# A change to a kernel

A Trainium2 kernel in raw Bass. Each change is traced through the code before it is run; then its result is given, and at the end why.

## The inputs

From the reference program:

~~~python
D_MODEL = 1024
BATCH = 1
SEQ = 2048
DEPTH = 1
CTX_LEN = 256
GRID_W = 64
D_MIX = D_MODEL
HEAD_DIM = 64
D_POOL = D_MIX // 4
D_RWKV = (D_MIX - D_POOL) // 2
D_HGRN = D_MIX - D_POOL - D_RWKV
POOL_WINDOWS = (2, 4, 8, 16)
N_POOL_GROUPS = len(POOL_WINDOWS)
POOL_GROUP = D_POOL // N_POOL_GROUPS
H_RWKV = D_RWKV // HEAD_DIM
H_HGRN = D_HGRN // HEAD_DIM
LORA_W = 64
LORA_A = 64
N_DIR = 2
HGRN_CHUNK = 32
D_RWKV_IN = 3 * D_RWKV + N_DIR * (LORA_W + LORA_A)
D_IN = D_POOL + D_RWKV_IN + 2 * D_HGRN + N_DIR * D_HGRN + D_MIX
ALPHA = float((2 * DEPTH) ** 0.25)
BETA = float((8 * DEPTH) ** -0.25)
LN_EPS = 1e-5
GN_EPS = 64e-5
RMS_EPS = 1e-6
DEPTH_2 = 2
INNER = D_MODEL
A_WIDTH = INNER // 2
B_WIDTH = INNER - A_WIDTH
B_HEADS = B_WIDTH // HEAD_DIM
B_KV_HEADS = B_HEADS // 4
KV_WIDTH = B_KV_HEADS * HEAD_DIM
CONV_WIDTH = 31
Q_BLOCK = 128
ROPE_THETA = 10000.0
C_WIDTH = INNER // 2
C_GROUPS = 4
C_GROUP_DIM = C_WIDTH // C_GROUPS
D_WIDTH = INNER - C_WIDTH
NA_ROWS = 8
def setup_inputs(seed=0):
    out = dict(first_inputs(seed))
    for name, value in second_inputs(seed + 1).items():
        if name != "x":
            out[name + "_2"] = value
    return out
def setup_inputs(seed=0):
    import zlib
    import numpy as np
    out = dict(_drawn_inputs(seed))
    spreads = {}
    factors = {'ctx': 3.826,
     'c_ctx': 3.764,
     'mod_b': 3.835,
     'pool_scale': 4.452,
     'rwkv_w_up': 3.406,
     'rwkv_a0': 8.0,
     'rwkv_gn_g': 7.727,
     'rwkv_gn_b': 8.0,
     'hgrn_norm_g': 7.279,
     'ln_b': 2.872,
     'ctx_2': 4.484,
     'ab_b_ada_2': 8.0,
     'ab_norm_g_2': 8.0,
     'ab_conv_b_2': 8.0,
     'ab_ln_g_2': 8.0,
     'ab_ln_b_2': 8.0,
     'ab_q_norm_g_2': 8.0,
     'ab_k_norm_g_2': 8.0,
     'cd_b_ada_2': 8.0,
     'cd_norm_g_2': 6.981,
     'cd_rpb_2': 8.0}
    for name, (base, spread) in spreads.items():
        noise = np.random.default_rng([zlib.crc32(name.encode()), seed]).standard_normal(out[name].shape)
        drawn = base * np.exp(spread * noise) if base else spread * noise
        out[name] = jnp.asarray(drawn.astype(out[name].dtype))
    for name, factor in factors.items():
        out[name] = (out[name] * factor).astype(out[name].dtype)
    return out
~~~

## The kernel

This version passes the check below. Parts that the changes do not touch are left out, as marked.

~~~python
from contextlib import ExitStack
import numpy as np
import concourse.bass as bass
from concourse import mybir
from concourse.alu_op_type import AluOpType as ALU
F32 = mybir.dt.float32
F32R = mybir.dt.float32r
ACT = mybir.ActivationFunctionType
AX = mybir.AxisListType.X
ds = bass.ds
P = 128
D = 1024
# ... lines 13 to 15 left out
T = SEQ + CTX
NT = 512
HD = 64
# ... lines 19 to 21 left out
        self.nc, self.ctx, self.name, self.all_sems = nc, ctx, name, []
# ... lines 23 to 26 left out
    def sb(self, name, shape, dt=F32):
        return self.ctx.enter_context(self.nc.sbuf_tensor(f"{self.name}_{name}", list(shape), dt))
    def banks(self, n):
        return [self.ctx.enter_context(self.nc.psum_tensor(f"{self.name}_bank{i}", [P, NT], F32)) for i in range(n)]
    def sem(self, name):
        self.all_sems.append(self.nc.alloc_semaphore(f"{self.name}_{name}"))
        return self.all_sems[-1]
# ... lines 34 to 37 left out
        self.eng, self.sem, self.done, self.base, self.n = eng, sem, 0, 0, 0
    def body(self, i, per):
        self.per, self.base, self.n = per, self.done + i * per, 0
# ... lines 41 to 117 left out
    W = 2 * P
# ... lines 119 to 125 left out
    CHUNKS = chunks_lat + [(SEQ, CTX)]
# ... lines 127 to 163 left out
        s.sem(x) for x in ("arrays_ready", "stored", "bon_ready", "bon_full", "bon_sum", "bon_out"))
# ... lines 165 to 461 left out
def norm_project(nc, name, x_lat, x_ctx, mod, gain, w, out, groups, ident, eps, later=(), conv=None, rwkv=None):
# ... lines 463 to 468 left out
    CHUNKS = [(c * NT, NT) for c in range(SEQ // NT)] + [(SEQ, CTX)]
    with ExitStack() as ctx:
# ... lines 471 to 498 left out
        with ExitStack() as ctx1:
# ... lines 500 to 504 left out
            idn = s1.sb("idn", [P, P])
# ... lines 506 to 519 left out
            ps = [ctx1.enter_context(nc.psum_tensor(f"{name}n_tr{u}", [P, KT, P], F32)) for u in range(2)]
            if later:
# ... lines 522 to 527 left out
                mp = [ctx1.enter_context(nc.psum_tensor(f"{name}n_mod{u}", [P, NT], F32)) for u in range(2)]
# ... lines 529 to 823 left out
        if conv:
            conv_w, conv_b, conv_out = conv
            K, R, HALF = conv_w.shape[0], conv_w.shape[0] // 2, SEQ // 2
            PARTS = [[(0, HALF, 0, HALF + R, R, 0)], [(HALF, HALF, HALF - R, SEQ, 0, 0), (SEQ, CTX, SEQ, CTX, R, HALF + 2 * R)]]
            SPAN = [HALF, HALF + 2 * R + CTX]
# ... lines 829 to 836 left out
            wt, cb = s.sb("wt", [P, 4, K]), s.sb("cb", [P, 4])
# ... lines 838 to 842 left out
        with nc.Block() as block:
# ... lines 844 to 892 left out
            def _(pe):
                for n in range(EARLY, M):
                    pe.wait_ge(w_split, n + 1)
                    for c, (t0, cnt) in chunks(n):
                        if uses(n, c):
                            pe.wait_ge(b_free[c], uses(n, c))
                        for k in range(KT):
                            mm = split_product(nc, ps[c][:, 0:cnt], [a[:, k, :] for a in w_part[n % 2]], [a[:, k, t0:t0 + cnt] for a in hT],
                                               k == 0, k == KT - 1)
                        mm.then_inc(b_full[c], 1)
            def copy_out(eng, copy, n, mine):
                if n >= EARLY + 2:
                    eng.wait_ge(o_out[n % 2], (n - EARLY) // 2 * 16)
                for c, (t0, cnt) in chunks(n):
                    if c in mine:
                        eng.wait_ge(b_full[c], uses(n, c) + 1)
                        copy(o[n % 2][:, t0:t0 + cnt], ps[c][:, 0:cnt]).then_inc(b_free[c], 1)
            @block.vector
            def _(dve):
                def convolve(i):
# ... lines 913 to 916 left out
                    for lo, hi in PADS[half]:
                        pads[0] += 1
                        nc.vector.memset(u[:, lo:hi], 0.0).then_inc(padded, 1)
# ... lines 920 to 929 left out
                    for k in range(K):
                        src, dst = u[:, k:k + SPAN[half]], (cz if k % 2 else y)[:, 0:SPAN[half]]
# ... lines 932 to 965 left out
            def _(act):
# ... lines 967 to 971 left out
                def cast_weights(n):
# ... lines 973 to 975 left out
                    nc.scalar.copy(w_part[n % 2][0][:], w_sb[n % 2][:]).then_inc(w_high, 1)
# ... lines 977 to 1001 left out
def out_project(nc, name, yT, zT, w, parts, kind, gain, bias):
    a = ALPHA if kind == "ln" else 1.0
    tiles = [(x_in, n, out, token0 + n * P, g) for g, (x_in, _, out, count, token0) in enumerate(parts) for n in range(count)]
    N = len(tiles)
    with ExitStack() as ctx:
# ... lines 1007 to 1018 left out
        st = [s.sb(f"st{u}", [P, 2, 6]) for u in range(2)]
# ... lines 1020 to 1035 left out
        with nc.Block() as block:
            @block.sync
            def _(sp):
# ... lines 1039 to 1053 left out
                for row, dst in rows:
                    sp.dma_start(dst[:], row.partition_broadcast(P)).then_inc(rows_in, 16)
# ... lines 1056 to 1064 left out
            def _(act):
# ... lines 1066 to 1069 left out
                for k in range(KT):
                    act.wait_ge(w_full[k], 16)
                    nc.scalar.copy(w_part[0][:, k, :], w_sb[:, k, :]).then_inc(w_high, 1)
# ... lines 1073 to 1086 left out
            def _(pe):
                def products(u, k):
                    for h in range(2):
                        mm = split_product(nc, ps[2 * u + h][:], [a[:, k, :] for a in m_part[u]],
                                           [a[:, k, h * NT:(h + 1) * NT] for a in w_part], k == 0, k == KT - 1)
                    return mm
                for u in range(2):
                    pe.wait_ge(m_split, u + 1)
                    for k in range(KT):
                        if u == 0:
                            pe.wait_ge(w_split, k + 1)
                        mm = products(u, k)
                    mm.then_inc(y_full, 1)
                with pe.Fori(0, N // 2 - 1) as i:
                    for u in range(2):
                        pe.wait_ge(m_split, i * 2 + u + 3)
                        pe.wait_ge(res_ready, i * 2 + u + 1)
                        for k in range(KT):
                            mm = products(u, k)
                        mm.then_inc(y_full, 1)
# ... lines 1107 to 1118 left out
            def _(dve):
# ... lines 1120 to 1125 left out
                def finish(t):
# ... lines 1127 to 1135 left out
                    dst = o if kind == "plain" else r
# ... lines 1137 to 1172 left out
class Pooling:
    ROWS, W = SEQ // HD, HD
# ... lines 1175 to 1240 left out
    def beside(self, act, n):
        pass
D_R = 384
MT_R = D_R // P
CH = T // P
DECAY = 0.6065306597126334
def step_of(d, c):
    nl, ncx = SEQ // P, CTX // P
    if d == 0:
        return c - nl if c >= nl else c + ncx
    return ncx - 1 - (c - nl) if c >= nl else ncx + nl - 1 - c
def rwkv_scan(nc, R, E, masks, levels, eye, ident, YR):
    C = HD
    NG = MT_R
    NU = 2 * NG
    NCX, NLT = CTX // P, SEQ // P
# ... lines 1257 to 1316 stand in the diff
                            m, d = divmod(u, 2)
# ... lines 1318 to 1324 stand in the diff
                            for d in range(2):
                                tok = k * (2 * P) + (b - 2) * P if d == 0 else k * (-2 * P) + (NS - 1 - b) * P
                                sp.dma_start(YR[d, g * P:(g + 1) * P, tok:tok + P], Y[g][:, d, :, :].rearrange("p c t -> p (c t)")).then_inc(y_out[g], 16)
                scan(step)
                for g in range(NG):
                    sp.wait_ge(y_out[g], 32 * (NLT + 1))
            @block.gpsimd
            def _(pool):
                for g in range(NG):
                    nc.gpsimd.memset(S[0][g][:], 0.0).then_inc(zeroed, 1)
                pool.wait_ge(const_in, 16 * 5)
# ... lines 1336 to 1342 stand in the diff
                    nc.gpsimd.tensor_tensor(x[:, X_I, :].rearrange("p (c t) -> p c t", c=2), ey[:].rearrange("p (c t) -> p c t", c=2),
                                            ends.unsqueeze(2).broadcast_to([P, 2, C]), ALU.mult)
# ... lines 1345 to 1364 stand in the diff
                    nxt = after(k, b)
                    if nxt:
                        fronts(*nxt)
                fronts(0, 0)
                scan(step)
            @block.tensor
            def _(pe):
                pe.wait_ge(const_in, 16 * 5)
# ... lines 1373 to 1395 stand in the diff
                    done = k * (2 * EVACS) + b * EVACS
                    if w == "z":
# ... lines 1398 to 1443 stand in the diff
                        else:
                            nxt = after(k, b)
                            made = nxt[0] * (2 * NU) + (nxt[1] + 1) * NU if nxt else NS * NU
                            pe.wait_ge(m4_done, made)
                        for u in range(2):
                            for cp, h in LANES:
                                t = CHUNKS[cp]
                                mm(gram[HEADS[h], cp, u * P:u * P + HD], tk[t, K_KA, u, HEADS[h]], tk[t, K_V, u, HEADS[h]], stop=False)
                            for cp, h in LANES:
                                t = CHUNKS[cp]
                                last = mm(gram[HEADS[h], cp, u * P:u * P + HD], tk[t, K_BE, u, HEADS[h]], x12[t, u, h, 1, :], start=False)
                            for cp, h in LANES:
                                t = CHUNKS[cp]
                                mm(gram[HEADS[h], cp, u * P + HD:(u + 1) * P], tk[t, K_V, u, HEADS[h]], tk[t, K_KR, u, HEADS[h]], stop=False)
                            for cp, h in LANES:
                                t = CHUNKS[cp]
                                last = mm(gram[HEADS[h], cp, u * P + HD:(u + 1) * P], x12[t, u, h, 1, :], tk[t, K_AR, u, HEADS[h]], start=False)
                    else:
                        n = 0 if w == "f" else 1
                        pe.wait_ge(evac[g], done + 12 + n)
                        for u in range(2):
# ... lines 1465 to 1525 stand in the diff
                    elif w in "fs":
                        n = 0 if w == "f" else 1
                        dve.wait_ge(prod[g], made + 14 + n)
                        if n == 0:
# ... lines 1530 to 1545 stand in the diff
    NLT, NCX = SEQ // P, CTX // P
    HU = HALF // P
    PHASES = [(m, d) for m in range(MT_R) for d in range(2)]
    NP = len(PHASES)
    WALK = [sorted(range(CH), key=lambda c: step_of(d, c)) for d in range(2)]
    NU = NP * CH
    ORDER = ((0, 1), (1, 0))
    LEAD, NK = 3, 5
    PAIRS = LV // 2
    MC = 2 * PAIRS * HD
    REGIONS = (slice(0, HALF), slice(HALF, SEQ), slice(SEQ, T))
    BLOCKS = [T >> (j + 1) for j in range(LV - 1)]
    STARTS = [sum(BLOCKS[:j]) for j in range(LV)]
    with ExitStack() as ctx:
        s = Scope(nc, ctx, "hg")
        q, v = [s.sb(f"q{u}", [P, SEQ]) for u in range(2)], [s.sb(f"v{u}", [P, T]) for u in range(2)]
# ... lines 1562 to 1565 left out
        LVL = [s.sb(f"lv{u}", [P, LV, HALF]) for u in range(2)]
        mk, idn = s.sb("mk", [P, 2, MC]), s.sb("idn", [P, P])
        ones = s.sb("ones", [P, P])
        KI = [s.sb(f"KI{u}", [P, 3, P]) for u in range(NK)]
        PR = [s.sb(f"P{u}", [P, 2, MC]) for u in range(2)]
        S = [s.sb(f"S{u}", [P, HD]) for u in range(6)]
        Y = [s.sb(f"Y{u}", [P, HALF]) for u in range(2)]
        sc = [ctx.enter_context(nc.psum_tensor(f"hg_sc{u}", [P, 2, NT], F32)) for u in range(2)]
        yb = ctx.enter_context(nc.psum_tensor("hg_yb", [P, 2, NT], F32))
        tb = [ctx.enter_context(nc.psum_tensor(f"hg_tb{u}", [P, NT], F32)) for u in range(2)]
# ... lines 1576 to 1611 left out
        with nc.Block() as block:
            @block.sync
            def _(sp):
# ... lines 1615 to 1629 left out
                sp.dma_start(mk[:], masks).then_inc(const_in, 16)
                sp.dma_start(idn[:], ident).then_inc(const_in, 16)
                sp.dma_start(ones[:], head_ones).then_inc(const_in, 16)
                load_z(1)
                for p, (m, d) in enumerate(PHASES):
# ... lines 1635 to 1638 left out
                    for w, t0 in enumerate(runs(d) if d else ()):
                        sp.wait_ge(y_added, m * NLT + (w + 1) * HU)
                        sp.dma_start(YH[m * P:(m + 1) * P, t0:t0 + HALF], Y[t0 // HALF][:]).then_inc(y_out[t0 // HALF], 16)
# ... lines 1642 to 1679 left out
            def _(act):
# ... lines 1681 to 1695 left out
                def level(p, w, j):
# ... lines 1697 to 1707 left out
                    nc.scalar.copy(early, keys).then_inc(k_level[w], 1)
                    act.wait_ge(q_step[w], (LV + 1) * p + j + 1)
                    nc.scalar.copy(late, asks).then_inc(q_level[w], 1)
                def turned(g):
                    if g >= NK:
                        act.wait_ge(sc_prod, g - NK + 1)
                        act.wait_ge(y_prod, latents(g - NK + 1))
                    act.wait_ge(t_prod, g + 1)
                    nc.scalar.copy(KI[g % NK][:].rearrange("p a t -> p (a t)"), tb[g % 2][:, 0:3 * P]).then_inc(t_evac, 1)
                def keep(g):
# ... lines 1718 to 1723 left out
                    nc.scalar.copy(Y[w][:, t:t + P].rearrange("p (a t) -> p a t", a=2), yb[:, :, 0:HD]).then_inc(y_kept, 1)
# ... lines 1725 to 1751 left out
            def _(dve):
# ... lines 1753 to 1779 left out
                def state(g, i):
                    p, n, m, d, c = unit(g)
                    at = 2 * c + ORDER[d][i]
                    dve.wait_ge(sc_prod, g + 1)
                    kv = sc[g % 2][:, ORDER[d][i], MC:MC + HD]
                    new = S[(2 * g + i + 1) % 6]
# ... lines 1786 to 1811 left out
                def add_same(p, w):
# ... lines 1813 to 1815 left out
                    nc.vector.tensor_tensor(Y[w][:], Y[w][:], k[p % 2][:, w * HALF:(w + 1) * HALF], ALU.add).then_inc(same_added, 1)
# ... lines 1817 to 1853 left out
            def _(pe):
                def turn(g):
# ... lines 1856 to 1866 left out
                    for a in range(2):
                        chunk = slice(c * P + a * HD, c * P + (a + 1) * HD)
                        for x in range(2):
                            last = nc.tensor.matmul(tb[g % 2][x * HD:(x + 1) * HD, (1 + a) * P:(2 + a) * P], v[m % 2][:, chunk], idn[:], start=True, stop=True)
                    last.then_inc(t_prod, 1)
                def front(g):
                    p, n, m, d, c = unit(g)
                    pe.wait_ge(t_evac, g + 1)
                    if g >= 2:
                        pe.wait_ge(states, 2 * (g - 1))
                        pe.wait_ge(pr_ready, latents(g - 1))
                    for a in range(2):
                        for h in range(2):
                            ra, rh = slice(a * HD, (a + 1) * HD), slice(h * HD, (h + 1) * HD)
                            last = nc.tensor.matmul(sc[g % 2][rh, a, MC:MC + HD], KI[g % NK][ra, 0, rh], KI[g % NK][ra, 1 + a, rh], start=True, stop=True)
                    if c < NLT:
                        w = (n - NCX) // HU
                        if (n - NCX) % HU == 0:
                            pe.wait_ge(q_level[w], LV * (p + 1))
                            pe.wait_ge(k_level[w], LV * (p + 1))
                        for j in range(LV):
                            for h in range(2):
                                for a in range(2):
                                    rh = slice(h * HD, (h + 1) * HD)
                                    t = (c * P + a * HD) % HALF
                                    tl = slice(t, t + HD)
                                    last = nc.tensor.matmul(sc[g % 2][side(a, j), h, spot(a, j)], LVL[w][rh, j, tl], LVL[w][rh, j, tl], start=True, stop=True)
                    last.then_inc(sc_prod, 1)
# ... lines 1895 to 1910 left out
                def back(g):
                    p, n, m, d, c = unit(g)
                    pe.wait_ge(pr_ready, latents(g + 1))
                    for i in range(PAIRS):
                        for a in range(2):
                            for h in range(2):
                                rh = slice(h * HD, (h + 1) * HD)
                                last = nc.tensor.matmul(yb[rh, a, 0:HD], KI[g % NK][:, 1 + a, rh], PR[g % 2][:, h, spot(a, 2 * i)],
                                                        start=False, stop=(i + 1 == PAIRS))
                    last.then_inc(y_prod, 1)
                def same(p, i):
# ... lines 1922 to 1927 left out
                    for h in range(2):
                        rh = slice(h * HD, (h + 1) * HD)
                        last = nc.tensor.matmul(yb[rh, i % 2, :], ones[:, rh], k[p % 2][:, i * NT:(i + 1) * NT], start=True, stop=True)
# ... lines 1931 to 1947 left out
def head_norm(nc, name, items, mean_ones, gather, spread, rope=None, before=None, later=None):
    with ExitStack() as ctx:
        s = Scope(nc, ctx, name)
        WMAX = max(it["w"] for it in items)
        NI, SLOTS, W, NG = len(items), 3, SEQ // 8, 8
# ... lines 1953 to 1969 left out
        bank = [banks[0:4], banks[4:8]]
        first = before[0](nc, ctx, *before[1], banks[4:8])
        MC = 384
# ... lines 1973 to 1982 left out
        sums, means, centered, squared, gathered, root, inverse = (
            s.sem(n) for n in ("sums", "means", "centered", "squared", "gathered", "root", "inverse"))
        spreaded, scaled, normed, turned, rotated, partial = (s.sem(n) for n in ("spread", "scaled", "normed", "turned", "rotated", "partial"))
# ... lines 1986 to 1995 left out
                def load(n):
                    it, u = items[n], n % SLOTS
                    if n >= SLOTS:
                        sp.wait_ge(stored[u], 16 * (n // SLOTS))
                    for dst, key in ((a, "a"), (b, "b"), (p, "plus")):
                        if it[key] is not None:
                            sp.dma_start(dst[u][:, 0:it["w"]], it[key]).then_inc(a_in[u], 16)
# ... lines 2003 to 2183 left out
    CHUNKS = [(c * NT, NT) for c in range(4)] + [(SEQ, CTX)]
# ... lines 2185 to 2296 left out
    def load(self, sp, h, q_src, k_src):
        sp.wait_ge(self.raw_used, h)
        for r in range(2):
            sp.dma_start(self.raw_q[r * HD:(r + 1) * HD, :], q_src).then_inc(self.raw_full, 16)
            sp.dma_start(self.raw_k[r * HD:(r + 1) * HD, :], k_src).then_inc(self.raw_full, 16)
# ... lines 2302 to 2316 left out
def attention(nc, QK, VT, ident, tops, yT, row0):
    NK = T // P
# ... lines 2319 to 2357 left out
        idn, one = s.sb("idn", [P, P]), s.sb("one", [P, HD])
# ... lines 2359 to 2723 left out
def fourier(nc, PT, w, dft_c, dft_l, yT):
# ... lines 2725 to 2729 left out
    ORDER = [BANKS, BANKS, BANKS, sorted(BANKS, key=lambda b: b[0])]
# ... lines 2731 to 2866 left out
def neighbours(nc, QKV, rpb, one_hot, ident, yT, row0):
    NH, QT, ROW = 8, SEQ // P, 64
    R, NDC, NDD = 8, 31, 16
# ... lines 2870 to 2872 left out
    def window(j):
        lo = min(max(2 * j - 4, 0), SEQ // ROW - R)
        inner = 2 <= j < QT - 2
        return lo, R + inner, lo - 2 * j + R - 1, inner
    with ExitStack() as ctx:
# ... lines 2878 to 2880 left out
        idn = s.sb("idn", [P, P])
# ... lines 2882 to 2901 left out
        ta, tb = (ctx.enter_context(nc.psum_tensor(f"na_t{n}", [P, NT], F32)) for n in "ab")
# ... lines 2903 to 2911 left out
        def slots(j):
            lo, rows, _, _ = window(j)
# ... lines 2914 to 2918 left out
        with nc.Block() as block:
            @block.sync
            def _(sp):
# ... lines 2922 to 2930 left out
                sp.dma_start(idn[:], ident).then_inc(idn_in, 16)
# ... lines 2932 to 2939 left out
            def _(pe):
                def scores(n):
                    p, j = STEPS[n]
                    lo, rows, _, _ = window(j)
# ... lines 2944 to 2994 left out
                nc.tensor.transpose(ta[0:64, 0:P], raw[:], idn[:]).then_inc(raw_turned, 1)
# ... lines 2996 to 3024 left out
            def _(dve):
                def add(n):
                    p, j = STEPS[n]
                    lo, rows, d0, inner = window(j)
# ... lines 3029 to 3034 left out
                def maxima(n):
# ... lines 3036 to 3038 left out
                    if window(j)[3]:
                        rows[0] += 1
                        row = sw[n % 2][:, :, NT:NKEY]
                        nc.vector.tensor_tensor(row, row, bi[:, 2 * p:2 * p + 2, R, :], ALU.add).then_inc(row_added, 1)
# ... lines 3043 to 3048 left out
                def inverse(n):
# ... lines 3050 to 3054 left out
                    nc.vector.tensor_copy(rep[:], rs[:].rearrange("p (h o) -> p h o", o=1).broadcast_to([P, 2, HD])).then_inc(rep_ready, 1)
# ... lines 3056 to 3069 left out
                nc.vector.memset(tb[:], 0.0).then_inc(zeroed, 1)
# ... lines 3071 to 3084 left out
                nc.vector.tensor_copy(bi[:], bt[:, :, 3:3 + R + 1, :]).then_inc(inner_ready, 1)
                dve.wait_ge(inner_ready, 1)
                nc.vector.memset(bi[0:64, :, R, :], MASK / SC).then_inc(masked, 1)
# ... lines 3088 to 3106 left out
            def _(act):
                def keep_ctx(n):
# ... lines 3109 to 3112 left out
                    nc.scalar.copy(sw[n % 2][:, :, NT:w + CTX], win[:, 1, :, 0:w + CTX - NT]).then_inc(ctx_out, 1)
# ... lines 3114 to 3122 left out
                def take(n, h):
# ... lines 3124 to 3127 left out
                    nc.scalar.copy(pt[n % 2][:, h, 4:4 + w, :].rearrange("p a b -> p (a b)"), tb[:, 0:w * P]).then_inc(tb_out, 1)
                def keep_values(p, t):
# ... lines 3130 to 3133 left out
                    nc.scalar.copy(v[p % 2][:, g[0]:g[-1] + 1, :].rearrange("p a b -> p (a b)"), ta[:, 0:len(g) * P]).then_inc(v_ready, 1)
# ... lines 3135 to 3161 left out
def program(nc, a, out):
# ... lines 3163 to 3167 left out
    R, E = scratch("rwkv_chunks", (CH, MT_R, 2, P, 5, P)), scratch("rwkv_ends", (P, 6, 2 * CH))
# ... lines 3169 to 3209 left out
def constants():
# ... lines 3211 to 3218 left out
            c["head_spread"][16 * j + h, j, h * HD:(h + 1) * HD] = 1
    t = np.arange(HD)
    c["inv_count"] = np.zeros((P, 2, HD), f)
    for g, win in enumerate((2, 4, 8, 16)):
        left = win // 2
        n = np.minimum(t + win - 1 - left, HD - 1) + 1 - np.maximum(t - left, 0)
        c["inv_count"][g % 2 * HD:(g % 2 + 1) * HD, g // 2] = 1.0 / n
    m = np.ones((2, T), f)
    m[0, 0::HD], m[1, HD - 1::HD] = 0, 0
    c["seg_64"] = np.broadcast_to(m, (P, 2, T)).copy()
    s, t = np.arange(P)[:, None], np.arange(P)[None]
    lv = np.zeros((P, 2, 7, P), f)
    for d in range(2):
        for j in range(7):
            b = 2 ** j
            late_t, late_s = t % (2 * b) >= b, s % (2 * b) >= b
            lv[:, d, j] = (s // (2 * b) == t // (2 * b)) & ((late_t & ~late_s) if d == 0 else (~late_t & late_s))
# ... lines 3236 to 3248 stand in the diff
    ang = np.concatenate([(tok // 64).astype(f)[:, None] * inv, (tok % 64).astype(f)[:, None] * inv], -1).astype(f)
    c["rope_cos"], c["rope_sin"] = (np.tile(np.repeat(fn(ang).T, 2, axis=0), (2, 1)).astype(f) for fn in (np.cos, np.sin))
    c["rope_swap"] = np.zeros((P, P), f)
    for i in range(0, P, 2):
        c["rope_swap"][i + 1, i], c["rope_swap"][i, i + 1] = -1.0, 1.0
    n = np.arange(P)
    a = 2 * np.pi * (np.outer(n, n) % P) / P
    c["dft_c"] = np.stack([np.cos(a), np.sin(a)], 1).astype(f)
    m = np.arange(256)[:, None]
    c["dft_l"] = np.zeros((P, 2, 8, 2, 256), f)
    for r in range(8):
        a = 2 * np.pi * ((m * (8 * np.arange(256)[None] + r)) % SEQ) / SEQ
        for j, v in enumerate((np.cos(a), -np.sin(a))):
            c["dft_l"][:, :, r, j] = v.reshape(2, P, 256).transpose(1, 0, 2)
    c["one_hot"] = np.zeros((64, 64, P), f)
    for wq in range(64):
# ... lines 3265 to 3289 left out
~~~

## The check

Each version is built for the chip and then run in the instruction-level simulator with its race detector on. The run must end, and the outputs must be finite and agree with the reference within bounds. A version can fail by a data race, a semaphore race, a deadlock, NaN or inf, wrong values, a read of memory that it has not written, or a refusal by the build. The simulator fills memory that was never written with NaN and refuses most reads of bytes that still belong to an earlier tile.

## Change 1, to the kernel above

~~~diff
--- before.py
+++ after.py
@@ -1257,60 +1257,79 @@
     NS = NCX + NLT
     LV = 6
     X_I, X_AL, X_RH, X_BE, X_KA, X_V = range(6)
-    K_AL, K_BE, K_KA, K_V, K_A, K_AR, K_KL, K_KR, K_AT, K_LB, K_Z, K_W0 = 0, 1, 2, 3, 4, 5, 6, 7, 8, 9, 15, 16
+    K_AL, K_BE, K_KA, K_V, K_A, K_AR, K_KL, K_KR, K_AT, K_S0, K_Z, K_W0 = 0, 1, 2, 3, 4, 5, 6, 7, 8, 9, 10, 11
     HEADS = [slice(h * HD, (h + 1) * HD) for h in range(2)]
     CHUNKS = [slice(c * C, (c + 1) * C) for c in range(2)]
     LANES = [(cp, h) for h in range(2) for cp in range(2)]
     PHASES = [(w, b) for b in range(1, LV) for w in "zn"] + [("x", 0), ("p", 0), ("f", 0), ("s", 0)]
-    AHEAD = {1: 0, 3: 1, 5: 2, 7: 3, 9: 4, 10: 5}
+    AHEAD = {0: 0, 2: 1, 4: 2, 6: 3, 8: 4, 9: 5}
     PRODS, EVACS = 15, 14
     with ExitStack() as ctx:
         s = Scope(nc, ctx, "rsc")
         X = [[s.sb(f"X{b}{u}", [P, 6, P]) for u in range(NU)] for b in range(2)]
         XE = [s.sb(f"XE{b}", [P, 2, P]) for b in range(2)]
-        TK = [[s.sb(f"TK{b}{g}", [P, 17, 2, P]) for g in range(NG)] for b in range(2)]
+        TK = [[s.sb(f"TK{b}{g}", [P, 12, 2, P]) for g in range(NG)] for b in range(2)]
         W = [[s.sb(f"W{b}{g}", [P, 2, 2, P]) for g in range(NG)] for b in range(2)]
         X12 = [s.sb(f"X12{g}", [P, 2, 2, 2, HD]) for g in range(NG)]
         PQ = [s.sb(f"PQ{g}", [P, 2, 2, 2, HD]) for g in range(NG)]
         GY = [s.sb(f"GY{g}", [P, 2, 2, 2, HD]) for g in range(NG)]
         Y = [s.sb(f"Y{g}", [P, 2, 2, HD]) for g in range(NG)]
         S = [[s.sb(f"S{a}{g}", [P, 2, HD]) for g in range(NG)] for a in range(2)]
-        mk = s.sb("mk", [P, 2, 5, C])
-        lv = s.sb("lv", [P, 2, LV, P])
+        mk = s.sb("mk", [P, 2, 6, C])
+        lv = s.sb("lv", [P, LV, 2, 2, P])
         ey = s.sb("ey", [P, P])
         idn = s.sb("idn", [P, P])
         e = s.sb("e", [P, NU, 2 * CH])
         gram = ctx.enter_context(nc.psum_tensor("rsc_gram", [P, 2, NT], F32))
-        pq = ctx.enter_context(nc.psum_tensor("rsc_pq", [P, 2, NT], F32))
-        db = [ctx.enter_context(nc.psum_tensor(f"rsc_db{g}", [P, NT], F32)) for g in range(NG)]
-        tb = ctx.enter_context(nc.psum_tensor("rsc_tb", [P, 4, P], F32))
+        db = [ctx.enter_context(nc.psum_tensor(f"rsc_db{g}", [P, 2, NT], F32)) for g in range(NG)]
         const_in, zeroed = s.sem("const_in"), s.sem("zeroed")
         x_in = [s.sems(f"x_in{b}", NU) for b in range(2)]
-        xe_ready, tl_full, tl_done, gram_full, m4_done, lb_part, lb_ready = (
-            s.sem(n) for n in ("xe_ready", "tl_full", "tl_done", "gram_full", "m4_done", "lb_part", "lb_ready"))
+        xe_ready, tl_full, tl_done, gram_full, m4_done, start_ready = (
+            s.sem(n) for n in ("xe_ready", "tl_full", "tl_done", "gram_full", "m4_done", "start_ready"))
         prod, evac, gy_done, y_out = (s.sems(n, NG) for n in ("prod", "evac", "gy_done", "y_out"))
         def scan(step):
             for n in range(NS):
                 step(n // 2, n % 2, n >= NCX)
         def after(k, b):
             return None if k == NLT // 2 and b == 1 else ((k, 1) if b == 0 else (k + 1, 0))
-        def walk(k, b, emit, phase, front):
+        def walk(k, b, emit, phase, turned, grams):
             nxt = after(k, b)
             for i, (w, lev) in enumerate(PHASES):
                 for g in range(NG):
                     phase(k, b, emit, w, lev, g)
+                    if nxt and i in AHEAD and g == 0:
+                        turned(*nxt, AHEAD[i])
                 if nxt and i in AHEAD:
-                    front(*nxt, AHEAD[i])
+                    grams(*nxt, AHEAD[i])
+        def other(t):
+            return slice(C, P) if t.start == 0 else slice(0, C)
+        def rows_of(u, t):
+            return t if u == 0 else other(t)
+        def alpha_rho(x, h, u, cp):
+            flat = x[HEADS[h], :, :].rearrange("p a t -> p (a t)")
+            if u % 2 == 0:
+                return x[HEADS[h], X_AL:X_RH + 1, CHUNKS[cp]]
+            if cp == 0:
+                return flat[:, X_AL * P + C:X_AL * P + 3 * C].rearrange("p (a t) -> p a t", a=2)
+            return flat[:, X_AL * P:X_AL * P + 6 * C].rearrange("p (a t) -> p a t", a=2)[:, :, 0:C]
         with nc.Block() as block:
             @block.sync
             def _(sp):
+                def load(b, u, src):
+                    x = X[b][u]
+                    if u % 2 == 0:
+                        sp.dma_start(x[:, X_AL:, :], src).then_inc(x_in[b][u], 16)
+                        return
+                    sp.dma_start(x[:, X_RH:, :], src[:, 1:, :]).then_inc(x_in[b][u], 16)
+                    for t in CHUNKS:
+                        sp.dma_start(x[:, X_AL, other(t)], src[:, 0, t]).then_inc(x_in[b][u], 16)
                 for dst, src in ((mk, masks), (lv, levels), (ey, eye), (idn, ident), (e, E)):
                     sp.dma_start(dst[:], src).then_inc(const_in, 16)
                 for b in range(2):
                     for u in range(NU):
                         m, d = divmod(u, 2)
                         c = NLT + b if d == 0 else NS - 1 - b
-                        sp.dma_start(X[b][u][:, X_AL:, :], R[c, m, d]).then_inc(x_in[b][u], 16)
+                        load(b, u, R[c, m, d])
                 def step(k, b, emit):
                     if k < NLT // 2:
                         for u in range(NU):
@@ -1318,7 +1337,7 @@
                             c = k * 2 + b if d == 0 else k * -2 + (NLT - 1 - b)
                             if d == 0:
                                 sp.wait_ge(evac[m], k * (2 * EVACS) + (b * EVACS + 12))
-                            sp.dma_start(X[b][u][:, X_AL:, :], R[c, m, d]).then_inc(x_in[b][u], 16)
+                            load(b, u, R[c, m, d])
                     if emit:
                         for g in range(NG):
                             sp.wait_ge(evac[g], k * (2 * EVACS) + (b + 1) * EVACS)
@@ -1336,7 +1355,7 @@
                 def scaled(k, b, u):
                     f = k * (2 * NU) + (b * NU + u)
                     x = X[b][u]
-                    pool.wait_ge(x_in[b][u], k * 16 + 16)
+                    pool.wait_ge(x_in[b][u], (k + 1) * (16 if u % 2 == 0 else 48))
                     if f >= 2:
                         pool.wait_ge(tl_full, f - 1)
                     ends = e[:, u, k * 4 + 2 * b:k * 4 + 2 * b + 2]
@@ -1345,20 +1364,17 @@
                     nc.gpsimd.tensor_tensor(XE[u % 2][:].rearrange("p a (c t) -> p a c t", c=2),
                                             x[:, X_BE:X_KA + 1, :].rearrange("p a (c t) -> p a c t", c=2),
                                             ends.unsqueeze(1).unsqueeze(3).broadcast_to([P, 2, 2, C]), ALU.mult).then_inc(xe_ready, 1)
-                def levels_of(k, b, u):
+                def start_of(k, b, u):
                     g, d, f = u // 2, u % 2, k * (2 * NU) + (b * NU + u)
                     pool.wait_ge(m4_done, f + 1)
                     tk = TK[b][g]
-                    nc.gpsimd.tensor_tensor(tk[:, K_LB:K_LB + LV, d, :], tk[:, K_A:K_A + 1, d, :].broadcast_to([P, LV, P]), lv[:, d, :, :],
-                                            ALU.mult).then_inc(lb_part, 1)
-                    pool.wait_ge(lb_part, f + 1)
-                    nc.gpsimd.tensor_tensor(W[b][g][:, d, :, :], tk[:, K_AT:K_LB + 1, d, :], ey[:].unsqueeze(1).broadcast_to([P, 2, P]),
-                                            ALU.add).then_inc(lb_ready, 1)
+                    nc.gpsimd.tensor_tensor(W[b][g][:, d, :, :], tk[:, K_AT:K_S0 + 1, d, :], ey[:].unsqueeze(1).broadcast_to([P, 2, P]),
+                                            ALU.add).then_inc(start_ready, 1)
                 def fronts(k, b):
                     scaled(k, b, 0)
                     scaled(k, b, 1)
                     for u in range(NU):
-                        levels_of(k, b, u)
+                        start_of(k, b, u)
                         if u + 2 < NU:
                             scaled(k, b, u + 2)
                 def step(k, b, emit):
@@ -1373,23 +1389,26 @@
                 pe.wait_ge(zeroed, NG)
                 def mm(out, l, r, start=True, stop=True):
                     return nc.tensor.matmul(out, l, r, start=start, stop=stop)
-                def front(k, b, u):
+                def turned(k, b, u):
                     f = k * (2 * NU) + (b * NU + u)
                     x = X[b][u]
-                    begun = f > 0
                     pe.wait_ge(xe_ready, f + 1)
-                    if begun:
-                        pe.wait_ge(tl_done, f)
+                    if f:
+                        pe.wait_ge(m4_done, f)
                     for j, src in enumerate((x[:, X_AL, :], XE[u % 2][:, 0, :], XE[u % 2][:, 1, :], x[:, X_V, :])):
-                        t = nc.tensor.transpose(tb[:, j, :], src, idn[:])
+                        t = nc.tensor.transpose(gram[:, 0, j * P:(j + 1) * P], src, idn[:])
                     t.then_inc(tl_full, 1)
-                    if begun:
-                        pe.wait_ge(m4_done, f)
+                def grams(k, b, u):
+                    f = k * (2 * NU) + (b * NU + u)
+                    x = X[b][u]
+                    pe.wait_ge(tl_done, f + 1)
                     for a, at in ((X_BE, 0), (X_KA, 2 * C)):
                         for cp, h in LANES:
-                            mm(gram[CHUNKS[cp], h, at:at + 2 * C], x[HEADS[h], a, CHUNKS[cp]], x[HEADS[h], X_AL:X_RH + 1, CHUNKS[cp]])
+                            mm(gram[CHUNKS[cp], h, at:at + 2 * C], x[HEADS[h], a, CHUNKS[cp]], alpha_rho(x, h, u, cp))
                     for cp, h in LANES:
-                        last = mm(gram[CHUNKS[cp], h, 4 * C:5 * C], x[HEADS[h], X_AL, CHUNKS[cp]], x[HEADS[h], X_BE, CHUNKS[cp]])
+                        mm(gram[CHUNKS[cp], h, 4 * C:5 * C], x[HEADS[h], X_AL, rows_of(u % 2, CHUNKS[cp])], x[HEADS[h], X_BE, CHUNKS[cp]])
+                    for cp, h in LANES:
+                        last = mm(gram[rows_of(u % 2, CHUNKS[cp]), h, 5 * C:6 * C], x[HEADS[h], X_BE, CHUNKS[cp]], x[HEADS[h], X_AL, rows_of(u % 2, CHUNKS[cp])])
                     last.then_inc(gram_full, 1)
                 def phase(k, b, emit, w, lev, g):
                     tk, wt, d = TK[b][g], W[b][g], db[g]
@@ -1398,46 +1417,43 @@
                         if lev == 1:
                             if g == 0:
                                 pe.wait_ge(tl_done, k * (2 * NU) + (b + 1) * NU)
-                            pe.wait_ge(lb_ready, k * (2 * NU) + (b * NU + 2 * g + 2))
+                            pe.wait_ge(start_ready, k * (2 * NU) + (b * NU + 2 * g + 2))
                         if done + lev > 1:
                             pe.wait_ge(evac[g], done + 2 * (lev - 1))
-                        for u in range(2):
+                        for h in range(2):
+                            for u in range(2):
+                                for t in CHUNKS:
+                                    last = mm(d[rows_of(u, t), u, HEADS[h]], tk[t, K_A, u, HEADS[h]], wt[t, u, 0, HEADS[h]])
+                        if lev == 1:
                             for h in range(2):
-                                for t in CHUNKS:
-                                    at = u * P + h * HD
-                                    last = mm(d[t, at:at + HD], tk[t, K_LB + lev, u, HEADS[h]], wt[t, u, 0, HEADS[h]])
-                        if lev == 1:
-                            for u in range(2):
-                                for h in range(2):
+                                for u in range(2):
                                     for t in CHUNKS:
-                                        at = 2 * P + u * P + h * HD
-                                        last = mm(d[t, at:at + HD], tk[t, K_KL, u, HEADS[h]], tk[t, K_V, u, HEADS[h]])
+                                        last = mm(d[rows_of(u, t), u, P + h * HD:P + (h + 1) * HD], tk[t, K_KL, u, HEADS[h]], tk[t, K_V, u, HEADS[h]])
                     elif w == "n":
                         pe.wait_ge(evac[g], done + 2 * lev - 1)
-                        for u in range(2):
-                            for h in range(2):
-                                at = 2 * u * P + h * HD
-                                if lev < LV - 1:
+                        for h in range(2):
+                            if lev < LV - 1:
+                                for u in range(2):
                                     for t in CHUNKS:
-                                        mm(d[t, at:at + HD], wt[t, u, 1, HEADS[h]], tk[t, K_Z, u, HEADS[h]])
-                                for t in CHUNKS:
-                                    last = mm(d[t, P + at:P + at + HD], tk[t, K_Z, u, HEADS[h]], wt[t, u, 1, HEADS[h]])
+                                        z = rows_of(u, t)
+                                        mm(d[t, u, HEADS[h]], wt[z, u, 1, HEADS[h]], tk[z, K_Z, u, HEADS[h]])
+                            for u in range(2):
+                                for z in CHUNKS:
+                                    last = mm(d[z, u, P + h * HD:P + (h + 1) * HD], tk[z, K_Z, u, HEADS[h]], wt[z, u, 1, HEADS[h]])
                     elif w == "x":
                         pe.wait_ge(evac[g], done + 10)
-                        for u in range(2):
-                            for h in range(2):
+                        for h in range(2):
+                            for u in range(2):
                                 for t in CHUNKS:
-                                    at = (2 * u + h) * P
-                                    last = mm(d[t, at:at + P], wt[t, u, 1, HEADS[h]], tk[t, K_AL:K_W0 + 1:K_W0 - K_AL, u, HEADS[h]])
+                                    z = rows_of(u, t)
+                                    last = mm(d[t, u, h * P:(h + 1) * P], wt[z, u, 1, HEADS[h]], tk[z, K_AL:K_W0 + 1:K_W0 - K_AL, u, HEADS[h]])
                     elif w == "p":
                         x12 = X12[g]
                         pe.wait_ge(evac[g], done + 11)
-                        if g:
-                            pe.wait_ge(evac[g - 1], done + 12)
                         for u in range(2):
                             for cp, h in LANES:
                                 t = CHUNKS[cp]
-                                last = mm(pq[HEADS[h], cp, u * P:(u + 1) * P], x12[t, u, h, 0, :], tk[t, K_BE:K_AR + 1:K_AR - K_BE, u, HEADS[h]])
+                                last = mm(d[HEADS[h], cp, u * P:(u + 1) * P], x12[t, u, h, 0, :], tk[t, K_BE:K_AR + 1:K_AR - K_BE, u, HEADS[h]])
                         last.then_inc(prod[g], 1)
                         if g:
                             pe.wait_ge(gy_done[g - 1], k * 2 + (b + 1))
@@ -1465,61 +1481,62 @@
                             cp = n if u == 0 else 1 - n
                             for q in HEADS:
                                 at = 2 * P + n * P + u * HD
-                                last = mm(d[q, at:at + HD], PQ[g][q, u, cp, 0, :], S[n][g][q, u, :])
+                                last = mm(d[q, 0, at:at + HD], PQ[g][q, u, cp, 0, :], S[n][g][q, u, :])
                         if emit:
                             for u in range(2):
                                 cp = n if u == 0 else 1 - n
                                 for q in HEADS:
                                     at = u * P + cp * HD
-                                    last = mm(d[q, at:at + HD], S[n][g][q, u, :], PQ[g][q, u, cp, 1, :])
+                                    last = mm(d[q, 0, at:at + HD], S[n][g][q, u, :], PQ[g][q, u, cp, 1, :])
                     last.then_inc(prod[g], 1)
                 for u in range(NU):
-                    front(0, 0, u)
-                scan(lambda k, b, emit: walk(k, b, emit, phase, front))
+                    turned(0, 0, u)
+                    grams(0, 0, u)
+                scan(lambda k, b, emit: walk(k, b, emit, phase, turned, grams))
             @block.scalar
             def _(act):
                 act.wait_ge(const_in, 16 * 5)
-                def front(k, b, u):
+                def turned(k, b, u):
                     act.wait_ge(tl_full, k * (2 * NU) + (b * NU + u + 1))
-                    nc.scalar.copy(TK[b][u // 2][:, K_AL:K_V + 1, u % 2, :], tb[:]).then_inc(tl_done, 1)
+                    nc.scalar.copy(TK[b][u // 2][:, K_AL:K_V + 1, u % 2, :], gram[:, 0, :].rearrange("p (a t) -> p a t", a=4)).then_inc(tl_done, 1)
                 def phase(k, b, emit, w, lev, g):
                     made = k * (2 * PRODS) + b * PRODS
                     if w == "z":
                         act.wait_ge(prod[g], made + 2 * lev - 1)
                         n = 2 if lev == 1 else 1
-                        nc.scalar.copy(TK[b][g][:, K_Z:K_Z + n, :, :].rearrange("p a u t -> p (a u t)"), db[g][:, 0:n * 2 * P]).then_inc(evac[g], 1)
+                        nc.scalar.copy(TK[b][g][:, K_Z:K_Z + n, :, :].rearrange("p a u t -> p u a t"), db[g][:, :, 0:n * P].rearrange("p u (a t) -> p u a t", a=n)).then_inc(evac[g], 1)
                     elif w == "x":
                         act.wait_ge(prod[g], made + 11)
-                        nc.scalar.mul(X12[g][:].rearrange("p u h a k -> p (u h a k)"), db[g][:], -1.0).then_inc(evac[g], 1)
+                        nc.scalar.mul(X12[g][:].rearrange("p u h a k -> p u (h a k)"), db[g][:, :, 0:2 * P], -1.0).then_inc(evac[g], 1)
                     elif w == "p":
                         act.wait_ge(prod[g], made + 13)
                         nc.scalar.copy(GY[g][:].rearrange("p c u a k -> p c (u a k)"), gram[:, :, 0:2 * P]).then_inc(gy_done[g], 1)
                 for u in range(NU):
-                    front(0, 0, u)
-                scan(lambda k, b, emit: walk(k, b, emit, phase, front))
+                    turned(0, 0, u)
+                scan(lambda k, b, emit: walk(k, b, emit, phase, turned, lambda k, b, u: None))
             @block.vector
             def _(dve):
                 dve.wait_ge(const_in, 16 * 5)
                 for g in range(NG):
                     dve.sem_inc(y_out[g], 32)
-                def front(k, b, u):
+                def grams(k, b, u):
                     f = k * (2 * NU) + (b * NU + u)
                     dve.wait_ge(gram_full, f + 1)
-                    dst = TK[b][u // 2][:, K_A:K_AT + 1, u % 2, :].rearrange("p a (h t) -> p h a t", h=2)
-                    src = gram[:, :, 0:5 * C].rearrange("p h (a t) -> p h a t", a=5)
-                    nc.vector.tensor_tensor(dst, src, mk[:, u % 2, :, :].unsqueeze(1).broadcast_to([P, 2, 5, C]), ALU.mult).then_inc(m4_done, 1)
+                    dst = TK[b][u // 2][:, K_A:K_S0 + 1, u % 2, :].rearrange("p a (h t) -> p h a t", h=2)
+                    src = gram[:, :, 0:6 * C].rearrange("p h (a t) -> p h a t", a=6)
+                    nc.vector.tensor_tensor(dst, src, mk[:, u % 2, :, :].unsqueeze(1).broadcast_to([P, 2, 6, C]), ALU.mult).then_inc(m4_done, 1)
                 def phase(k, b, emit, w, lev, g):
                     made = k * (2 * PRODS) + b * PRODS
                     d = db[g]
                     if w == "n":
                         dve.wait_ge(prod[g], made + 2 * lev)
                         lo = 0 if lev < LV - 1 else 1
-                        wt = W[b][g][:, :, lo:, :]
-                        nc.vector.tensor_tensor(wt, wt, d[:].rearrange("p (u a t) -> p u a t", u=2, a=2)[:, :, lo:, :], ALU.subtract).then_inc(evac[g], 1)
+                        made_of = lv[:, lev, :, lo:, :].bitcast(mybir.dt.uint32)
+                        nc.vector.copy_predicated(W[b][g][:, :, lo:, :], made_of, d[:, :, 0:2 * P].rearrange("p u (a t) -> p u a t", a=2)[:, :, lo:, :]).then_inc(evac[g], 1)
                     elif w == "p":
                         dve.wait_ge(prod[g], made + 12)
                         for u in range(2):
-                            src = pq[:, :, u * P:(u + 1) * P].rearrange("p c (a t) -> p c a t", a=2)
+                            src = d[:, :, u * P:(u + 1) * P].rearrange("p c (a t) -> p c a t", a=2)
                             plus = X[b][2 * g + u][:, X_I:X_RH + 1:X_RH - X_I, :].rearrange("p a (c t) -> p c a t", c=2)
                             last = nc.vector.tensor_tensor(PQ[g][:, u, :, :, :], src, plus, ALU.add)
                         last.then_inc(evac[g], 1)
@@ -1530,16 +1547,16 @@
                             dve.wait_ge(gy_done[g], k * 2 + (b + 1))
                         gs = GY[g][:].rearrange("p c u a k -> p (c u a) k")
                         gs = gs[:, 0::6, :] if n == 0 else gs[:, 4:1:-2, :]
-                        sums = d[:, 2 * P + n * P:2 * P + (n + 1) * P].rearrange("p (u k) -> p u k", u=2)
+                        sums = d[:, 0, 2 * P + n * P:2 * P + (n + 1) * P].rearrange("p (u k) -> p u k", u=2)
                         st = nc.vector.tensor_tensor(S[1 - n][g][:], sums, gs, ALU.add)
                         if n and emit:
                             dve.wait_ge(y_out[g], k * 64 + (b - 1) * 32)
-                            st = nc.vector.tensor_tensor(Y[g][:], d[:, 0:2 * P].rearrange("p (u c t) -> p u c t", u=2, c=2),
+                            st = nc.vector.tensor_tensor(Y[g][:], d[:, 0, 0:2 * P].rearrange("p (u c t) -> p u c t", u=2, c=2),
                                                          GY[g][:, :, :, 1, :].rearrange("p c u t -> p u c t"), ALU.add)
                         st.then_inc(evac[g], 1)
                 for u in range(NU):
-                    front(0, 0, u)
-                scan(lambda k, b, emit: walk(k, b, emit, phase, front))
+                    grams(0, 0, u)
+                scan(lambda k, b, emit: walk(k, b, emit, phase, lambda k, b, u: None, grams))
 def hgrn(nc, PT, q0, i0, z0, masks, ident, head_ones, YH):
     LV = 6
     HALF = SEQ // 2
@@ -3236,13 +3253,13 @@
     spots = [[lv[0:HD, :, 2 * i + (x != half), 0:HD] for x in range(2) for i in range(3)] for half in range(2)]
     c["hgrn_masks"] = np.concatenate([np.concatenate(x, 2) for x in spots], 0)
     s, t = np.arange(HD)[:, None], np.arange(HD)[None]
-    c["rwkv_masks"], c["rwkv_levels"] = np.zeros((P, 2, 5, HD), f), np.zeros((P, 2, 6, P), f)
+    c["rwkv_masks"], c["rwkv_levels"] = np.zeros((P, 2, 6, HD), f), np.zeros((P, 6, 2, 2, P), f)
     for d in range(2):
         strict, incl = (s < t, s <= t) if d == 0 else (s > t, s >= t)
         small = lv[0:HD, d, 0:6, 0:HD].copy()
-        small[:, 0] *= -1
-        c["rwkv_masks"][:, d] = np.tile(np.stack([strict, incl, strict, incl, small[:, 0].T], 1), (2, 1, 1))
-        c["rwkv_levels"][:, d] = np.tile(small, (2, 1, 2))
+        c["rwkv_masks"][:, d] = np.tile(np.stack([-1.0 * strict, incl, strict, incl, -small[:, 0].T, -small[:, 0]], 1), (2, 1, 1))
+        for way, x in enumerate((small.transpose(2, 1, 0), small)):
+            c["rwkv_levels"][:, :, d, way] = np.tile(x, (2, 1, 2))
     c["eye_64"] = np.tile(np.eye(HD, dtype=f), (2, 2))
     tok = np.arange(SEQ)
     inv = f(10000.0) ** (-np.arange(16, dtype=f) / f(16))
~~~

### Trace

**Step 1, the hunks.**
- Constants: K_LB (6 slots) goes, K_S0 = 9, K_Z = 10, K_W0 = 11; AHEAD moves to i = 0,2,4,6,8,9.
- Buffers: TK has 12 slots, mk 6 masks, lv is [P,LV,2,2,P]. `pq` and `tb` go; `db[g]` becomes two banks. Semaphores lb_part/lb_ready are replaced by start_ready.
- walk: `turned` after the g == 0 phase, `grams` after all g. New helpers other, rows_of, alpha_rho.
- sync: `load` uses three DMAs for odd u, with X_AL halves exchanged.
- pool: wait of 16 or 48; start_of only adds the identity.
- tensor: transposes into gram bank 0; a sixth gram product; new row placement in z, n, x; p into `d`.
- scalar, vector: new source shapes; `copy_predicated` instead of subtract.
- constants: signs, sixth mask, level masks both ways.

**Step 2, space and slots.** PSUM: gram 2 banks + 3 × 2 = 8 if NG is 3 (MT_R = 384/128 = 3). Eight banks of 2 KiB fill PSUM exactly; before, it was 2+2+3+1 = 8. TK loses 5 slots × 1 KiB × 6 = 30 KiB and lv gains 6 KiB, so SBUF shrinks. `K_AL:K_W0+1:K_W0-K_AL` is 0:12:11, giving slots 0 and 11, inside 12.

**Step 3, loads.** For odd u, `x[:, X_RH:, :]` has 4 entries and `src[:, 1:, :]` has 4. The two X_AL pieces put chunk 0 in columns 64:128 and chunk 1 in 0:64. Three DMAs add 48, and `(k + 1) * 48` is the full total. Could load k+1 fill load k's count? It is issued after evac[m] reaches 12 of step (k,b), which depends on Pool having passed that wait. No mixing. That same evac follows the PE, Pool and DVE reads of X.

**Step 4, alpha_rho.** AL begins at flat 128 and RH at 256. Odd, cp 0: 192:320 yields AL chunk 0 (192:256) and RH chunk 0 (256:320). Odd, cp 1: 128:512 in two runs of 192, first 64 of each: 128:192 is AL chunk 1, 320:384 is RH chunk 1. Both are right, within 768.

**Step 5, gram contents.** Slots 4..9 receive A, AR, KL, KR, AT, S0; 6C = 384 columns fit a bank. AT takes AL chunk cp from its exchanged columns and writes rows CHUNKS[cp]. S0 writes exchanged rows for odd u. The masks are -strict, incl, strict, incl, -small0.T, -small0, in that order. The tiled eye is the same in both halves, so W0 stands in natural rows and W1 in exchanged rows for u = 1.

**Step 6, row bookkeeping, u = 1.** z: K_A and W0 are both natural, and Z is written to the other half; K_W0 likewise from K_KL and K_V. n: W1[z] and Z[z] match, W0's update lands at t, W1's at z. x: W1[z] with AL (exchanged by the load) and K_W0 (exchanged) lands at t. X12 then meets natural BE and AR. Contraction partitions agree everywhere.

**Step 7, the algebra.** Is an unmasked product valid? Before level lev, W is block diagonal D. The level block of D·A^T·D depends only on that block of A, because D does not mix blocks. W holds zero there beforehand, so replacement equals the former subtraction, with the minus sign now in K_A. K_A has no other reader in the printed phases. lv way 0 is [t,lev,s], way 1 [s,lev,t], matching W0 and W1. Mask bits of 1.0 are nonzero and of +0.0 zero; `small[:, 0] *= -1` is gone, so no -0.0 enters lv.

**Step 8, copy_predicated operands.** Output [P,2,2,128], mask and data alike; at lev 5 lo = 1 gives [P,2,1,128] for all three. Mask in SBUF, a single tensor in PSUM, all starting at partition 0. The compiler's start-partition rule for CopyPredicated is met. The argument order cannot be confirmed from printed lines.

**Step 9, gram bank 0 shared by transposes.** turned waits `m4_done, f`, so the prior DVE read of gram ended. grams waits `tl_done, f + 1`, so the ACT read ended. At i = 0 of a new step, is ACT's GY read for g = 2 over? PE's s phase waits evac[2] ≥ done+13; that increment is the DVE f phase, after `dve.wait_ge(gy_done[g]`. Covered. In the other direction phase p waits m4_done for all six of the next step, or NS*NU at the end; i = 9 precedes p at i = 11.

**Step 10, deadlock.** At i = 2, PE runs z g0, turned(1) (needs m4_done of 0, made by DVE grams at i = 0), z g1, z g2, grams(1). ACT copies z g0, then turned(1), then z g1, z g2: same order. At i = 9, turned(5) needs m4_done of u = 4, made at i = 8. Pool: scaled(u+2) follows start_of(u), which needs only m4_done of u. No cycle.

**Step 11, db hazards.** z waits evac 2(lev-1), n waits 2lev-1, x 10, p 11, f 12, s 13; each covers the last reader of `d`. The dropped evac[g-1] wait guarded the shared pq only. p's sums sit in columns 0:256 of both banks and f writes only after their evacuation.

**Step 12, different row tiles in one bank.** The PSUM page of the Trainium skill says different row tiles must not write one bank × quadrant together. z, u = 1: row half t to the opposite output half in bank 1, one row half per output half. n, u = 1: update W0 sends row 1 to output 0 in bank 1, then W1 sends row 0 to output 0 in bank 1, with no wait between. Between them stands u = 0, z = 0, on array tile (row 0, column 0), which the later product also needs. Starts and ends are in program order and all have 64 columns, so the later product begins after that one streamed, roughly when the row 1 product is over. The return into h = 1 is separated the same way. A small residual risk remains. In p, row cp goes to bank cp; grams, row h to bank h.

**Step 13, TK and W of the next step.** ACT writes TK[1-b] after tl_full, which follows every earlier PE read in order. Pool writes W after m4_done, which follows gram_full. The x-phase reads are older.

**Step 14, weighing.** No definite fault emerged. The riskiest new access is the transpose into gram bank 0 after GY, closed by the s phase's wait on evac 13 behind `gy_done`. Residual doubts are the n-phase row tiles and the form of copy_predicated. The forecast is a pass.

Verdict before the run: it passes the check (chance of passing: 82 in 100).

### Result

The version failed with a data race.

~~~text
PsumBankConflict: PSUM bank conflict (core 0): PE WRITE(rsc_db0) and the earlier PE WRITE(rsc_db0) both use PSUM bank 3, partitions 0-31, and nothing orders them: the earlier instruction is PE instruction #4286 and engine PE is only synchronized with PE instructions through #4235. PSUM collision: two Tensor Engine matmuls from different row tiles (stationary operands at SBUF partitions 64 and 0, tiling mode 64x64) write the same PSUM bank quadrant (partitions 0-63 and 0-63) without ordering. The PE array runs different row tiles of one tiling mode concurrently; on trn2 this is NRT error 1004 (PSUM_COLLISION) at 4 or more fp32 columns per matmul and silently wrong sums at 1-2 columns.
Prior Instruction I-10678 :  PE Matmult out=[dt.float32@rsc_db0_set+512:[[1024, 64], [1, 64]]] in=[dt.float32@rsc_TK00_set+199296:[[3072, 64], [1, 64]], dt.float32@rsc_W00_set+33152:[[512, 64], [1, 64]]] start_tensor_calc=True stop_tensor_calc=True tile_size=(64, 64) tile_position=(64, 0) 
Current Instruction I-10682 :  PE Matmult out=[dt.float32@rsc_db0_set+640:[[1024, 64], [1, 64]]] in=[dt.float32@rsc_W00_set+384:[[512, 64], [1, 64]], dt.float32@rsc_TK00_set+2688:[[3072, 64], [1, 64]]] start_tensor_calc=True stop_tensor_calc=True tile_size=(64, 64) tile_position=(0, 0) 
~~~

## Trying a fix

Step 12 named this pair: u = 1 in n, rsc_db0's second bank (bank 3), tile row 64 at +512, then row 0 at +640. Its program-order argument supplies no ordering. The W1 products need a bank whose rows map straight, and bank 0 has room.

~~~diff
--- before.py
+++ after.py
@@ -1440,5 +1440,5 @@
                             for u in range(2):
                                 for z in CHUNKS:
-                                    last = mm(d[z, u, P + h * HD:P + (h + 1) * HD], tk[z, K_Z, u, HEADS[h]], wt[z, u, 1, HEADS[h]])
+                                    last = mm(d[z, 0, (1 + u) * P + h * HD:(1 + u) * P + (h + 1) * HD], tk[z, K_Z, u, HEADS[h]], wt[z, u, 1, HEADS[h]])
                     elif w == "x":
                         pe.wait_ge(evac[g], done + 10)
@@ -1532,6 +1532,9 @@
                         dve.wait_ge(prod[g], made + 2 * lev)
                         lo = 0 if lev < LV - 1 else 1
-                        made_of = lv[:, lev, :, lo:, :].bitcast(mybir.dt.uint32)
-                        nc.vector.copy_predicated(W[b][g][:, :, lo:, :], made_of, d[:, :, 0:2 * P].rearrange("p u (a t) -> p u a t", a=2)[:, :, lo:, :]).then_inc(evac[g], 1)
+                        for a in range(lo, 2):
+                            made_of = lv[:, lev, :, a, :].bitcast(mybir.dt.uint32)
+                            src = d[:, :, 0:P] if a == 0 else d[:, 0, P:3 * P].rearrange("p (u t) -> p u t", u=2)
+                            last = nc.vector.copy_predicated(W[b][g][:, :, a, :], made_of, src)
+                        last.then_inc(evac[g], 1)
                     elif w == "p":
                         dve.wait_ge(prod[g], made + 12)
~~~

In n, bank 0 then holds three straight products in columns 0:384, and bank 1 only the crossed W0 update, so each bank half has one row tile. Two copies with disjoint outputs replace one; the increment stays on the last, as in p, so evac still counts 14 per step. Phases z, x, p, f and s keep one row tile per bank half between waits. Wrong values or a fault after this point remain possible, but the retraced layouts agree. Chance of passing: 85 in 100.

The patched version passed the check.

The run confirms that the bank conflict is gone and the two masked copies give accepted values; the patched version was not run on a chip. The patch cures the fault: in `"n"` the W1 products of u = 1 move to bank 0, where those of u = 0 already were, and the crossed W0 update has bank 1 to itself, with no wait added. The exchanged rows and the masked replacement stay. Given up is the single `copy_predicated` for both ways at levels 1 to 4.

## Why change 1 failed

The deciding rule stands in the message and on the PSUM page of the Trainium skill: matmuls from different row tiles of one tiling mode must not write one bank quadrant unordered. Before change 1, both products of `"n"` took operands and output from the same `t`, so each output half had one row tile. A chip is exposed to error 1004 at 64 columns; this exact spacing was not run on a chip.

The trace in hindsight. Step 12 found the pair and its missing wait, then excused it: "so the later product begins after that one streamed, roughly when the row 1 product is over". That turned starts and ends in program order, plus a guessed duration, into exclusion. The tensor engine page of the Trainium skill describes matmuls of different row tiles running concurrently, with starts about 4 ns apart.

The printed loop has no semaphore wait between the two products, so by the rule that step 12 itself cited the fault was already there at lev 1. Rows 64-127 have the mirror pair by the same lines; the message names the one in rows 0-63. Step 12's "The return into h = 1 is separated the same way" is false as a safeguard: the h = 0 product from row tile 0 and the h = 1 product from row tile 64 also write rows 0-63 of that bank with no wait between.

Step 14's "No definite fault emerged" and its forecast of a pass inherit this error. Its other doubt, the form of `copy_predicated`, did not fail: the patched version passed with the same argument order.

To carry over. Where matmuls use only some of the array's rows, list for each PSUM bank and quadrant the row tile of every writer. Two writers from different row tiles of one tiling mode race unless a wait or an explicit drain puts the later one after the completion of the earlier one. Queue order, with other matmuls of that mode between them as here, does not do that.
